# A change to a kernel

A Trainium2 kernel in raw Bass. Each change is traced through the code before it is run; then its result is given, and at the end why.

## The inputs

From the reference program:

~~~python
D_MODEL = 1024
BATCH = 1
SEQ = 512
DEPTH = 2
DEC_BATCH = 8
DEC_SEQ = 8
PAST_LEN = 1024
PAGE_SIZE = 128
N_META = 16
N_BRANCH = 4
BRANCH_W = 256
D_FF = 2816
CONV_C = 256
CONV_K = 31
RET_HEADS = 4
RET_DK = 64
RET_DV = 64
GLA_HEADS = 4
GLA_DK = 32
GLA_DV = 64
GLA_RANK = 16
GLA_TAU = 16.0
DIFF_HEADS = 4
DIFF_HD = 32
DIFF_VD = 2 * DIFF_HD
REL_BUCKETS = 32
REL_MAX_DIST = 128
CHUNK = 128
Q_BLOCK = 128
ROPE_BASE = 10000.0
EPS = 1e-6
IN_SIZES = (CONV_C, CONV_C,
            RET_HEADS * RET_DK, RET_HEADS * RET_DK, RET_HEADS * RET_DV, RET_HEADS * RET_DV,
            GLA_HEADS * GLA_DK, GLA_HEADS * GLA_DK, GLA_HEADS * GLA_DV, GLA_HEADS * GLA_DV, GLA_RANK,
            DIFF_HEADS * 2 * DIFF_HD, DIFF_HEADS * 2 * DIFF_HD, DIFF_HEADS * DIFF_VD,
            N_BRANCH * D_MODEL)
N_IN = sum(IN_SIZES)
kernel_name = "hybrid_gated_branch_decoder_step"
~~~

The reference program's inputs, by name, type and shape:

~~~text
x_prompt: float32 [1, 512, 1024]
x_sample: float32 [8, 8, 1024]
cache_k: float32 [2, 80, 128, 4, 64]
cache_v: float32 [2, 80, 128, 4, 64]
page_table: int32 [8, 8]
state_ret: float32 [2, 8, 4, 64, 64]
state_gla: float32 [2, 8, 4, 32, 64]
state_conv: float32 [2, 8, 30, 256]
meta_tokens: float32 [16, 1024]
rel_bias: float32 [32, 4]
norm_ffn1: float32 [2, 1024]
ffn1_gate: float32 [2, 1024, 2816]
ffn1_up: float32 [2, 1024, 2816]
ffn1_down: float32 [2, 2816, 1024]
norm_mix: float32 [2, 1024]
w_in: float32 [2, 1024, 7184]
b_in: float32 [2, 7184]
conv_w: float32 [2, 31, 256]
conv_b: float32 [2, 256]
conv_ln_g: float32 [2, 256]
conv_ln_b: float32 [2, 256]
ret_gn: float32 [2, 4, 64]
gla_alpha_w: float32 [2, 16, 128]
gla_alpha_b: float32 [2, 128]
gla_gn: float32 [2, 4, 64]
q_norm: float32 [2, 32]
k_norm: float32 [2, 32]
lam_q1: float32 [2, 32]
lam_k1: float32 [2, 32]
lam_q2: float32 [2, 32]
lam_k2: float32 [2, 32]
diff_subln: float32 [2, 64]
w_branch: float32 [2, 4, 256, 1024]
w_out: float32 [2, 1024, 1024]
norm_ffn2: float32 [2, 1024]
ffn2_gate: float32 [2, 1024, 2816]
ffn2_up: float32 [2, 1024, 2816]
ffn2_down: float32 [2, 2816, 1024]
~~~

## The kernel

This version passes the check below. Parts that the changes do not touch are left out, as marked.

~~~python
from contextlib import ExitStack
import math
import numpy as np
import concourse.bass as bass
from concourse import mybir
F32 = mybir.dt.float32
F32R = mybir.dt.float32r
U32 = mybir.dt.uint32
I32 = mybir.dt.int32
ALU = mybir.AluOpType
ACT = mybir.ActivationFunctionType
AX_X = mybir.AxisListType.X
ds = bass.ds
P = 128
D, FF, DEPTH = 1024, 2816, 2
KD, KF = D // P, FF // P
NB, NT = 8, 8
META, SEQ = 16, 512
TS = NB * NT
T = TS + META + SEQ
HALF = T // 2
LP = META + SEQ
PAST, PAGE = 1024, 128
PAGES = PAST // PAGE
POOL = NB * PAGES * 5 // 4
H = 4
# ... lines 27 to 31 left out
WINDOWS = 5
# ... lines 33 to 47 left out
DQ, DK, RQ, RK, GQ, GK, RG, GR, CG, CA = 0, 2, 4, 6, 8, 9, 10, 12, 14, 16
NZ = len(Z_COLS)
# ... lines 50 to 56 left out
P_CB, P_LG, P_LB = P_CW + 2 * CK, P_CW + 2 * CK + 2, P_CW + 2 * CK + 4
# ... lines 58 to 64 left out
REL = PAST + NT
RL = REL + 127
SKEW = P - 1 + LP
GAMMA = [1.0 - 2.0 ** (-5 - h) for h in range(H)]
LEVELS = (128, 64, 32, 16, 8, 4, 2)
def window(w):
    return (0, TS + META) if w == 0 else (TS + META + P * (w - 1), P)
level_items = [(n, w) for n in range(len(LEVELS) + 1) for w in range(WINDOWS)
               if w or n == 0 or LEVELS[n - 1] <= META]
def items_through(n):
    return sum(m <= n for m, _ in level_items)
def level_start(b):
    return 0 if b <= NT else TS if b <= META else TS + META
def split_cols(ap):
    return ap.rearrange("p (h t) -> p h t", h=2)
def build(nc, h_in, wstream, wlow, params, vbias, cache_k, cache_v, page_table, st_ret, st_gla,
# ... lines 81 to 84 left out
    skewed = nc.dram_tensor("bias_skewed", (P * (H * SKEW + 1),), F32).ap()
    gate_rows = nc.dram_tensor("gate_rows", (KD, P, EARLY, T), F32).ap()
    h_rows = nc.dram_tensor("h_rows", (P, STAGES, T), F32).ap()
    with ExitStack() as ctx:
# ... lines 89 to 112 left out
        ssum = keep("ssum", [P, 2 * NB * (CK - 1 + NT)])[:, 0:T]
# ... lines 114 to 119 left out
        pages = keep("pages", [1, NB * PAGES], I32)
        assert at <= nc.sbuf_usable_end, at
        TB = 4 * T
        Z = place("Z", [P, NZ, T], F32, arena)
        V = place("V", [P, WINDOWS, 768], F32, arena + NZ * TB)
        od = place("od", [P, 2, T], F32, arena + NZ * TB + 15360)
        work = arena + NZ * TB + 15360 + 2 * TB
        GL = V[96:112, 0, 0:T]
# ... lines 128 to 137 left out
        s_bias = area("s_bias", [P, PAST + NT], 32768)
        new_bias = area("new_bias", [P, 4, TS], 36896)
        new_mask = area("new_mask", [P, 4, TS], 37920)
        qbd = area("qbd", [P, 2, NB, 32], 38944)
# ... lines 142 to 145 left out
        s_half = area("s_half", [P, 2, 2 * NT], 49952)
        p_bias = area("p_bias", [P, H, LP], 0)
# ... lines 148 to 152 left out
        dec = area("dec", [P, H, P], 27264)
        dec0 = area("dec0", [P, H, 80], 29312)
        gq = area("gq", [P, 2, 208], 30592)
        gk = area("gk", [P, 2, 208], 32256)
        seqs = area("seqs", [P, NB], 33920)
        ss = area("ss", [P, 2, NB, P], 33984)
        vm = area("vm", [P, 2, NB, P], 42176)
        rqh = area("rqh", [P, 2, T], 0)
        rkh = area("rkh", [P, 2, T], 4736)
        rtmp = area("rtmp", [P, 2, 2, T], 9472)
        rkt = area("rkt", [P, WINDOWS, 2, P], 9472)
# ... lines 164 to 168 left out
        g_kt = area("g_kt", [P, WINDOWS, P], 9472)
        g_sc = area("g_sc", [P, WINDOWS, 512], 12032)
        g_vm = area("g_vm", [P, NB, 256], 22272)
# ... lines 172 to 174 left out
        g_ss = area("g_ss", [P, NB, 256], 39552)
        aw = area("aw", [P, P], 50368)
        g_seqs = area("g_seqs", [P, NB], 31488)
# ... lines 178 to 183 left out
        ue_s = place("ue_s", [P, 2, NB, CK - 1 + NT], F32, sum_room)
# ... lines 185 to 202 left out
        ps = ctx.enter_context(nc.psum_tensor("ps", [P, 8, 512], F32))
# ... lines 204 to 254 left out
        ret_tables_loaded = msem("ret_tables_loaded")
        rope_swapped, rope_turned, ret_scaled, ret_blocks, ret_keys, ret_scores, ret_decayed, ret_mixed, ret_evac, ret_update, ret_state = (
            msem(n) for n in ("rope_swapped", "rope_turned", "ret_scaled", "ret_blocks", "ret_keys", "ret_scores",
                              "ret_decayed", "ret_mixed", "ret_evac", "ret_update", "ret_state"))
        ret_spread, ret_s_update, ret_s_state = msem("ret_spread"), msem("ret_s_update"), msem("ret_s_state")
        decay_tables_loaded, gla_tables_loaded = msem("decay_tables_loaded"), msem("gla_tables_loaded")
        alpha_taken, masks_loaded = msem("alpha_taken"), msem("level_masks_loaded")
        alpha_product, alpha_log, gla_summed, gla_exp_b, gla_diff, gla_exp_last, gla_scaled, gla_blocks, gla_keys = (
            msem(n) for n in ("alpha_product", "alpha_log", "gla_summed", "gla_exp_b", "gla_diff", "gla_exp_last",
                              "gla_scaled", "gla_blocks", "gla_keys"))
        lvl_diff, lvl_exp, lvl_ready, lvl_scores, lvl_taken = (msem("level_" + n) for n in ("diff", "exp", "ready", "scores", "taken"))
        gla_mixed, gla_evac, gla_update, gla_state, gla_spread, gla_s_update, gla_s_state = (
# ... lines 267 to 290 left out
        POOL_LOADS = ((vb_loaded, 1), (low_loaded, 1), (attn_tables_loaded, 9), (prompt_bias_loaded, 1),
                      (ret_tables_loaded, 8), (decay_tables_loaded, 2), (masks_loaded, 2), (gla_tables_loaded, 2), (conv_loaded, 2),
# ... lines 293 to 371 left out
        def _(pl):
# ... lines 373 to 387 left out
            pl.dma_start(bass.AP(tensor=skewed.tensor, offset=skewed.offset, ap=[[H * SKEW + 1, P], [SKEW, H], [1, SKEW]]),
                         bass.AP(tensor=scratch.tensor, offset=scratch.offset + RL - SKEW, ap=[[0, P], [2 * RL, H], [1, SKEW]])
# ... lines 390 to 392 left out
            with pl.Fori(0, DEPTH) as l:
# ... lines 394 to 397 left out
                pl.dma_start(vb[:, :], vbias[ds(l, 1)].to_broadcast([P, 768])).then_inc(vb_loaded, 16)
# ... lines 399 to 405 left out
                for t in range(NT):
                    src = bass.AP(tensor=scratch.tensor, offset=scratch.offset + NT - 1 - t,
                                  ap=[[RL, 16], [1, PAST + NT]])
                    pl.dma_start(s_bias[t:P - NT + t + 1:NT, :], src).then_inc(attn_tables_loaded, 16)
# ... lines 410 to 412 left out
                pl.dma_start(v_out[ds(l, 1), 0:80, 0:1].rearrange("a p w n -> (a p) (w n)"), V[0:80, 0, 512:768]).then_inc(mixers_stored, 16)
                pl.dma_start(v_out[ds(l, 1), :, 1:WINDOWS].rearrange("a p w n -> (a p) w n"), V[:, 1:WINDOWS, 512:768]).then_inc(mixers_stored, 16)
# ... lines 415 to 419 left out
                for j in range(2):
                    pl.dma_start(convs_out[ds(l, 1), :, j:j + 1].rearrange("a p j b r -> (a p) (j b) r"),
                                 ue_s[:, j, :, NT:NT + CK - 1]).then_inc(mixers_stored, 16)
# ... lines 423 to 426 left out
                src = bass.AP(tensor=skewed.tensor, offset=skewed.offset + P - 1, ap=[[H * SKEW, P], [SKEW, H], [1, LP]])
                pl.dma_start(p_bias[:, :, :], src).then_inc(prompt_bias_loaded, 16)
                pl.wait_ge(sample_placed, 4)
                pl.dma_start(rope[:, :, :], c_rope).then_inc(ret_tables_loaded, 16)
                pl.dma_start(perm[:, :], c_perm).then_inc(ret_tables_loaded, 16)
                pl.dma_start(dec[:, :, :], c_dec).then_inc(ret_tables_loaded, 16)
                pl.dma_start(dec0[0:80, :, :], c_dec0).then_inc(ret_tables_loaded, 16)
                pl.dma_start(gq[:, :, :], c_gq).then_inc(ret_tables_loaded, 16)
                pl.dma_start(gk[:, :, :], c_gk).then_inc(ret_tables_loaded, 16)
                pl.dma_start(seqs[0:TS, :], c_seq).then_inc(ret_tables_loaded, 16)
                pl.dma_start(ss[:, :, :, :], st_ret[ds(l, 1)].rearrange("a p j b n -> (a p) j b n")).then_inc(ret_tables_loaded, 16)
                pl.dma_start(aw[96:112, :], params[ds(l, 1), 0:16, P_AW:P_AW + P].rearrange("a p n -> (a p) n")).then_inc(decay_tables_loaded, 16)
                pl.wait_ge(prompt_scores, WINDOWS * H)
# ... lines 440 to 443 left out
                pl.wait_ge(ret_state, WINDOWS)
                pl.dma_start(ret_out[ds(l, 1)].rearrange("a p j n -> (a p) j n"), rst[:, :, :]).then_inc(mixers_stored, 16)
                pl.wait_ge(ret_s_state, 1)
                pl.dma_start(rets_out[ds(l, 1)].rearrange("a p j b n -> (a p) j b n"), ss[:, :, :, :]).then_inc(mixers_stored, 16)
                pl.wait_ge(mixers_stored, 16 * (MIXER_STORES - 2))
                pl.dma_start(g_ss[:, :, :], st_gla[ds(l, 1)].rearrange("a p b n -> (a p) b n")).then_inc(gla_tables_loaded, 16)
                pl.dma_start(g_seqs[0:TS, :], c_seq).then_inc(gla_tables_loaded, 16)
                pl.wait_ge(gla_state, WINDOWS)
# ... lines 452 to 467 left out
        def _(act):
# ... lines 469 to 519 left out
            def link(ins):
                chain[0] += 1
                ins.then_inc(scalar_chain, 1)
# ... lines 523 to 540 left out
            def attention_sample(l):
# ... lines 542 to 555 left out
                for p in range(4):
# ... lines 557 to 566 left out
                    if p == 0:
# ... lines 568 to 570 left out
                        for j in range(2):
                            act.wait_ge(conv_loaded, 32)
                            act.wait_ge(conv_gated, j + 1)
                            act.activation(ue_s[:, j, :, CK - 1:CK - 1 + NT], glu[:, j, 0:TS].rearrange("p (b t) -> p b t", b=NB),
# ... lines 575 to 585 left out
            def prompt_steps():
                return [(j, h) for j in range(WINDOWS) for h in range(H)]
            def attention_prompt(l):
                def exps(x):
                    n = META if x < H else P
                    ns = META + P * (x // H)
# ... lines 592 to 619 left out
            def retention(l):
# ... lines 621 to 628 left out
                for w in range(WINDOWS):
                    n = window(w)[1]
                    act.wait_ge(ret_blocks, w + 1)
                    act.activation(rkt[0:n, w, :, :], ps[0:n, w % 2, 0:256].rearrange("p (j c) -> p j c", j=2), ACT.Copy).then_inc(ret_keys, 1)
# ... lines 633 to 645 left out
            def gla(l):
                for w in range(WINDOWS):
                    n = window(w)[1]
                    act.wait_ge(gla_blocks, w + 1)
                    act.activation(g_kt[0:n, w, :], ps[0:n, 4 + w % 2, 0:P], ACT.Copy).then_inc(gla_keys, 1)
# ... lines 651 to 668 left out
            def head_norms(l):
                gate_out(l, 20)
                act.wait_ge(lvl_scores, len(level_items))
# ... lines 672 to 754 left out
        def _(pe):
            def products(p, slot, blocks, k0, xh, xl, start=True, stop=True, wh=None, wl=None):
                wh = w_hi[:, slot, :, :] if wh is None else wh
                wl = w_lo[:, slot, :, :] if wl is None else wl
                for k in range(blocks[0], blocks[1]):
                    for n, (wp, xp) in enumerate(((wh, xh), (wl, xh), (wh, xl))):
                        for half in range(2):
                            mm = pe.matmul(ps[:, 2 * p + half, 0:HALF], wp[:, k, :],
                                           xp[:, k0 + k - blocks[0], half * HALF:(half + 1) * HALF],
# ... lines 764 to 768 left out
            def sum_tile(p, mat, tile, start=True, stop=True):
                for half in range(2):
                    mm = pe.matmul(ps[:, 2 * p + half, 0:HALF], mat, tile[:, half * HALF:(half + 1) * HALF], start=start, stop=stop)
# ... lines 772 to 869 left out
            def attention_sample(l):
# ... lines 871 to 883 left out
                for p in range(4):
# ... lines 885 to 913 left out
                    for r0 in (0, 64):
                        mm = pe.matmul(ps[r0:r0 + 64, 5, 0:256], s_turn[0:TS, 8, r0:r0 + 64], V[0:TS, 0, 512:768], start=False, stop=True)
# ... lines 916 to 920 left out
            def attention_prompt(l):
                steps = [(j, h) for j in range(WINDOWS) for h in range(H)]
# ... lines 923 to 937 left out
                def outputs(x):
# ... lines 939 to 944 left out
                    for s in range(j):
                        pe.matmul(out, V[:, s + 1, vc:vc + 64], p_turn[:, x % 2, s * P:(s + 1) * P], start=s == 0, stop=False)
                    pe.matmul(out, V[64:64 + META, 0, vc:vc + 64], p_meta[64:64 + META, x % 2, 0:n],
# ... lines 948 to 965 left out
                    if x:
                        outputs(x - 1)
                outputs(len(steps) - 1)
            def retention(l):
                pe.wait_ge(prompt_evac, 10)
                pe.wait_ge(decay_tables_loaded, 16 * 2)
                for half in range(2):
                    mm = pe.matmul(ps[:, 4 + half, 0:HALF], aw[96:112, :], GL[:, half * HALF:(half + 1) * HALF], start=True, stop=True)
                mm.then_inc(alpha_product, 1)
                pe.wait_ge(ret_tables_loaded, 16 * 8)
                for t in range(4):
                    if t >= 2:
                        pe.wait_ge(rope_turned, t - 1)
                    sum_tile(t % 2, perm[:, :], Z[:, RQ + t, :]).then_inc(rope_swapped, 1)
                early_gates(l, 8)
                pe.wait_ge(ret_scaled, 1)
                for w in range(WINDOWS):
                    c0, n = window(w)
                    if w >= 2:
                        pe.wait_ge(ret_keys, w - 1)
                    pe.transpose(ps[0:n, w % 2, 0:P], rkh[:, 0, c0:c0 + n], ident[:, :])
                    pe.transpose(ps[0:n, w % 2, P:2 * P], rkh[:, 1, c0:c0 + n], ident[:, :]).then_inc(ret_blocks, 1)
                def scores(w):
                    c0, n = window(w)
                    for h in range(H):
                        r0 = 64 * (h % 2)
                        mm = pe.matmul(ps[0:n, h % 2, h // 2 * n:(h // 2 + 1) * n], Z[r0:r0 + 64, RK + h // 2, c0:c0 + n],
                                       Z[r0:r0 + 64, RQ + h // 2, c0:c0 + n], start=True, stop=True)
                    mm.then_inc(ret_scores, 1)
                pe.wait_ge(ret_keys, WINDOWS)
                scores(0)
                for w in range(WINDOWS):
                    c0, n = window(w)
                    early_gates(l, 2)
                    pe.wait_ge(ret_decayed, w + 1)
                    if w + 1 < WINDOWS:
                        scores(w + 1)
                    if w == 0:
                        pe.wait_ge(alpha_taken, 1)
                    if w >= 2:
                        pe.wait_ge(ret_evac, w - 1)
                    if w:
                        pe.wait_ge(ret_state, w)
                    for j in range(2):
                        out = ps[:, 2 + w % 2, P * j:P * j + n]
                        for i in range(2):
                            h = 2 * j + i
                            pe.matmul(out[64 * i:64 * i + 64, :], V[0:n, w, 64 * h:64 * h + 64], rsc[0:n, w % 2, h * n:(h + 1) * n],
                                      start=True, stop=True)
                        if w:
# ... lines 1016 to 1023 stand in the diff
                        mm = pe.matmul(ps[:, 4 + w % 2, P * j:P * j + P], rkt[r0:r0 + rows, w, j, :], V[r0:r0 + rows, w, P * j:P * j + P],
                                       start=True, stop=True)
                    mm.then_inc(ret_update, 1)
                early_gates(l, 6)
                pe.wait_ge(ret_evac, WINDOWS)
# ... lines 1029 to 1036 stand in the diff
                for w in range(WINDOWS):
                    c0, n = window(w)
                    if w == 0:
                        pe.wait_ge(ret_evac, WINDOWS)
                    if w >= 2:
                        pe.wait_ge(gla_keys, w - 1)
                    pe.transpose(ps[0:n, 4 + w % 2, 0:P], g_kh[:, c0:c0 + n], ident[:, :]).then_inc(gla_blocks, 1)
                early_gates(l, 8)
                pe.wait_ge(ret_s_state, 1)
                for idx, (n, w) in enumerate(level_items):
                    c0, cols = window(w)
                    pe.wait_ge(lvl_ready, n + 1)
                    if idx:
                        pe.wait_ge(lvl_taken, idx)
                    if idx == 1:
                        pe.wait_ge(gla_keys, WINDOWS)
                    for h in range(H):
                        if n == 0:
                            k, q = Z[32 * h:32 * h + 32, GK, :], Z[32 * h:32 * h + 32, GQ, :]
                        else:
                            k, q = g_kl[32 * h:32 * h + 32, n % 2, :], g_ql[32 * h:32 * h + 32, n % 2, :]
                        mm = pe.matmul(ps[0:cols, h, 0:cols], k[:, c0:c0 + cols], q[:, c0:c0 + cols], start=True, stop=True)
                    mm.then_inc(lvl_scores, 1)
                    early_gates(l, 1)
                pe.wait_ge(lvl_taken, len(level_items))
                pe.wait_ge(gla_tables_loaded, 16 * 2)
                for w in range(WINDOWS):
                    c0, n = window(w)
                    if w >= 2:
                        pe.wait_ge(gla_evac, w - 1)
                    if w:
                        early_gates(l, 3 if w == 1 else 4)
                        pe.wait_ge(gla_state, w)
                    for j in range(2):
                        out = ps[:, w % 2, P * j:P * j + n]
                        for i in range(2):
                            h = 2 * j + i
                            pe.matmul(out[64 * i:64 * i + 64, :], V[0:n, w, 256 + 64 * h:320 + 64 * h], g_sc[0:n, w, h * n:(h + 1) * n],
                                      start=True, stop=True)
                        if w:
                            mm = pe.matmul(out, g_st[:, P * j:P * j + P], g_qh[:, c0:c0 + n], start=False, stop=True, skip_group_check=True)
                        else:
                            for b in range(NB):
                                mm = pe.matmul(out[:, NT * b:NT * b + NT], g_ss[:, b, P * j:P * j + P], g_qh[:, NT * b:NT * b + NT],
                                               start=False, stop=True, skip_group_check=True)
                    mm.then_inc(gla_mixed, 1)
                    r0, rows = (64, META) if w == 0 else (0, P)
                    pe.matmul(ps[:, 2 + w % 2, 0:256], g_kt[r0:r0 + rows, w, :], V[r0:r0 + rows, w, 256:512], start=True, stop=True).then_inc(gla_update, 1)
# ... lines 1085 to 1092 stand in the diff
                pe.wait_ge(gla_s_state, 1)
                pe.wait_ge(gla_evac, WINDOWS)
                pe.wait_ge(conv_done, 1)
                for j in range(2):
                    sum_tile(j, ones[:, 1, :], branch_tiles[2 + j]).then_inc(hn_summed, 1)
                for j in range(2):
                    mm = sum_tile(2, ones[:, 0, :], branch_tiles[j], start=j == 0, stop=j == 1)
                mm.then_inc(hn_summed, 1)
                for i, (banks, width, tiles) in enumerate(HEAD_NORMS):
                    pe.wait_ge(hn_squared, i + len(tiles))
                    if i < 3:
                        pe.wait_ge(hn_centered, (1, 2, 4)[i])
                    else:
                        pe.wait_ge(hn_log_ready, i - 2)
                    for n in range(len(tiles)):
                        mm = sum_tile(banks, ones[:, 0 if width == 256 else 1, :], hn_sq[:, (i + n) % 4, :], start=n == 0, stop=n == len(tiles) - 1)
                    mm.then_inc(hn_totalled, 1)
                    if i in (3, 6):
                        early_gates(l, 8)
            def gates(l):
                pe.wait_ge(hn_log_ready, 7)
                pe.sem_inc(phases_entered, 1)
                with pe.Fori(0, 2) as i:
                    for mm in range(4):
                        m = i * 4 + mm
                        quad, slot = l * QUADS + U_MERGE // RING + i * 2 + mm // 2, mm % 2 * 2
                        unit_ready(quad, slot)
                        pe.wait_ge(gate_tanh, m + KD * EARLY)
                        products(3, slot, (0, 8), 0, x_hi, x_lo).then_inc(units_multiplied, 1)
                        unit_ready(quad, slot + 1)
                        pe.wait_ge(br_split, 8)
                        for b in range(4):
                            if b in (0, 3):
                                pe.wait_ge(branch_taken, m * 4 + 4 + b // 3)
                            last = products(BRANCH_BANKS[b], slot + 1, (2 * b, 2 * b + 2), 2 * b, br_hi, br_lo)
                            last.then_inc(*((branch_products, 1) if b < 3 else (units_multiplied, 1)))
                pe.wait_ge(branch_taken, 4 * KD + 4)
                pe.drain().then_inc(mixers_left, 1)
            pe.sem_inc(units_multiplied, RING)
            pe.wait_ge(consts_loaded, 16 * CONSTS)
            pe.wait_ge(bias_row_made, 1)
            for n, c in enumerate(range(0, RL, 512)):
                mm = pe.matmul(ps[0:16, 4 + n, 0:min(512, RL - c)], rb[0:33, :], bucket[0:33, c:min(c + 512, RL)], start=True, stop=True)
            mm.then_inc(bias_row_made, 1)
            pe.wait_ge(bias_row_made, 3)
            with pe.Fori(0, DEPTH) as l:
                gate_up(l, 0, U_FFN1)
                residual(l, 0, U_DOWN1, DOWN_BLOCKS, hid_hi, hid_lo, l * 2 * KF)
                norm(l, 1)
                project(l)
                attention_sample(l)
# ... lines 1144 to 1152 left out
        def _(v):
# ... lines 1154 to 1224 left out
            def link(ins):
                chain[0] += 1
                ins.then_inc(vector_chain, 1)
                v.wait_ge(vector_chain, chain[0])
            def project(l):
# ... lines 1230 to 1232 left out
                for g in range(3):
                    for w in range(WINDOWS):
# ... lines 1235 to 1241 left out
                        v.tensor_tensor(V[0:n, w, 256 * g:256 * g + 256], ps[0:n, idx % 8, 0:256], vb[0:n, 256 * g:256 * g + 256], ALU.add).then_inc(v_ready, 1)
# ... lines 1243 to 1251 left out
            def attention_sample(l):
# ... lines 1253 to 1264 left out
                for j in range(2):
                    for g in range(4):
                        ins = v.tensor_copy(qbd[32 * g:32 * g + 32, j, :, 8 * g:8 * g + 8],
                                            Z[32 * g:32 * g + 32, DQ + j, 0:TS].rearrange("p (b t) -> p b t", b=NB))
                ins.then_inc(queries_placed, 1)
# ... lines 1270 to 1272 left out
                link(v.tensor_tensor(new_bias[:, :, :].rearrange("p a (b s) -> p a b s", s=NT),
                                     new_mask[:, :, :].rearrange("p a (b s) -> p a b s", s=NT),
                                     s_bias[:, None, None, PAST:PAST + NT].to_broadcast([P, 4, NB, NT]), ALU.add))
                part = early_taps // 9
                for p in range(4):
# ... lines 1278 to 1300 left out
                    for h2 in range(2):
                        for j in range(2):
# ... lines 1303 to 1305 left out
                            ins = v.tensor_tensor(od[64 * h2:64 * h2 + 64, j, 2 * NT * p:2 * NT * (p + 1)].rearrange("p (b t) -> p b t", b=2),
                                                  s_half[64 * h2:64 * h2 + 64, j, :].rearrange("p (b t) -> p b t", b=2), rows[:, :, c + 8:c + 16], ALU.add)
                    ins.then_inc(sample_placed, 1)
# ... lines 1309 to 1312 left out
            early_taps = len(taps) - steps_taps * WINDOWS * H
# ... lines 1314 to 1317 left out
                v.wait_ge(conv_gated, 2)
                v.memset(ue_p[:, :, 0:CK - 1], 0.0).then_inc(conv_gated, 1)
            def conv_taps(first, end):
                if first == 0:
                    v.wait_ge(conv_rows, 4)
                    v.wait_ge(conv_gated, 3)
                for n in range(first, end):
                    k, j, part = taps[n]
                    tap = prm[:, P_CW + CK * j + k:P_CW + CK * j + k + 1]
                    if part:
                        src = ue_p[:, j, k:k + LP]
                        dst = Z[:, CG + j, TS:T]
                    else:
                        src = ue_s[:, j, :, k:k + NT]
                        dst = Z[:, CG + j, 0:TS].rearrange("p (b t) -> p b t", b=NB)
                    if k == 0:
                        v.tensor_scalar(dst, src, tap, prm[:, P_CB + j:P_CB + j + 1], ALU.mult, ALU.add).then_inc(conv_steps, 1)
                    else:
                        v.wait_ge(conv_steps, n - 3)
                        v.scalar_tensor_tensor(dst, src, tap, dst, ALU.mult, ALU.add).then_inc(conv_steps, 1)
            def gate_low(l, f):
                split_low(l * QUADS + (U_GATES + f) // RING + 1, f % RING)
            def attention_prompt(l):
                steps = [(j, h) for j in range(WINDOWS) for h in range(H)]
                def biased(x):
                    j, h = steps[x]
                    n = META if j == 0 else P
                    ns = META + P * j
                    t0 = 0 if j == 0 else META + P * (j - 1)
                    v.wait_ge(prompt_scores, x + 1)
                    if x >= 2:
                        v.wait_ge(prompt_turned, x - 1)
                    for i in range(2):
                        src = ps[0:n, 2 * i:2 * i + 2, :].rearrange("p b c -> p (b c)")[:, 0:ns]
                        ins = v.tensor_tensor_reduce(out=p_prob[0:n, x % 2, i, 0:ns], in0=src, in1=p_bias[0:n, h, LP - P - t0:LP - P - t0 + ns],
                                                     scale=ATT_SCALE, scalar=-3e38, op0=ALU.add, op1=ALU.max, accum_out=small[0:n, x % 2, 4 + i:5 + i])
                    link(ins)
                    v.tensor_scalar(small[0:n, x % 2, 0:2], small[0:n, x % 2, 4:6], -1.0, None, ALU.mult).then_inc(prompt_max, 1)
                v.wait_ge(z_ready, NZ + 1)
                v.wait_ge(prompt_bias_loaded, 16)
                v.wait_ge(sample_turned, 4)
                biased(0)
                for x, (j, h) in enumerate(steps):
                    n = META if j == 0 else P
                    ns = META + P * j
                    v.wait_ge(prompt_exp, 2 * (x + 1))
                    sums = small[0:n, x % 2, 2:4]
                    link(v.reciprocal(sums, sums))
                    link(v.tensor_tensor(sums[:, 1:2], sums[:, 1:2], coef[0:n, 4:5], ALU.mult))
                    one, two = p_prob[0:n, x % 2, 0, 0:ns], p_prob[0:n, x % 2, 1, 0:ns]
                    link(v.tensor_scalar(one, one, sums[:, 0:1], None, ALU.mult))
# ... lines 1369 to 1374 stand in the diff
                v.wait_ge(conv_steps, len(taps))
                v.sem_inc(conv_done, 1)
            def by_window(ap, j=None):
                return ap[:, TS + META:T].rearrange("p (w t) -> p w t", t=P)
            def retention(l):
                v.wait_ge(ret_tables_loaded, 16 * 8)
                v.wait_ge(prompt_pt, 20)
                v.wait_ge(prompt_pv, 20)
                for t in range(4):
                    a, b = rtmp[:, t % 2, 0, :], rtmp[:, t % 2, 1, :]
                    scale = 1.0 if t < 2 else 64 ** -0.5
                    v.scalar_tensor_tensor(a, Z[:, RQ + t, :], scale, rope[:, 0, :], ALU.mult, ALU.mult)
                    v.wait_ge(rope_swapped, t + 1)
                    link(v.scalar_tensor_tensor(split_cols(b), pair(t % 2), scale, split_cols(rope[:, 1, :]), ALU.mult, ALU.mult))
                    v.tensor_tensor(Z[:, RQ + t, :], a, b, ALU.add).then_inc(rope_turned, 1)
                gate_low(l, 9)
                v.wait_ge(rope_turned, 4)
                v.memset(rst[:, :, :], 0.0)
                for src, table, dst in ((RQ, gq, rqh), (RK, gk, rkh)):
                    for j in range(2):
                        v.tensor_tensor(dst[:, j, 0:80], Z[:, src + j, 0:80], table[:, j, 0:80], ALU.mult)
                        ins = v.tensor_tensor(by_window(dst[:, j, :]), by_window(Z[:, src + j, :]),
                                              table[:, j:j + 1, 80:208].to_broadcast([P, 4, P]), ALU.mult)
                ins.then_inc(ret_scaled, 1)
                def decayed(w):
                    n = window(w)[1]
                    v.wait_ge(ret_scores, w + 1)
                    if w >= 2:
                        v.wait_ge(ret_mixed, w - 1)
                    table = dec[:, :, :] if w else dec0[0:80, :, :]
                    src = ps[0:n, 0:2, 0:2 * n].rearrange("p i (j t) -> p i j t", j=2)
                    v.tensor_tensor(rsc[0:n, w % 2, 0:H * n].rearrange("p (j i t) -> p i j t", j=2, i=2), src,
                                    table.rearrange("p (j i) t -> p i j t", j=2), ALU.mult).then_inc(ret_decayed, 1)
                v.wait_ge(decay_tables_loaded, 16 * 2)
                v.wait_ge(alpha_log, 1)
                link(v.scalar_tensor_tensor(g_eb, g_eb, 0.0, g_b, ALU.min, ALU.subtract))
                link(v.tensor_scalar(g_eb, g_eb, 1.0 / 16, None, ALU.mult))
                v.tensor_tensor_scan(g_b, reset, g_eb, 0.0, ALU.mult, ALU.add).then_inc(gla_summed, 1)
                v.wait_ge(gla_summed, 1)
                for c0, n, size in ((0, NB, NT), (TS, 1, META), (TS + META, 4, P)):
                    src = g_b[:, c0:c0 + n * size].rearrange("p (n t) -> p n t", n=n)
                    ins = v.tensor_tensor(g_rest[:, c0:c0 + n * size].rearrange("p (n t) -> p n t", n=n),
                                          src[:, :, size - 1:size].to_broadcast([P, n, size]), src, ALU.subtract)
                ins.then_inc(gla_diff, 1)
                link(v.tensor_scalar(Z[:, GQ, :], Z[:, GQ, :], 32 ** -0.5, None, ALU.mult))
                decayed(0)
                for w in range(WINDOWS):
                    if w + 1 < WINDOWS:
                        decayed(w + 1)
                    v.wait_ge(ret_mixed, w + 1)
                    v.wait_ge(ret_update, w + 1)
                    if w == 2:
                        v.wait_ge(gla_exp_b, 1)
                        v.tensor_tensor(g_qh[:, :], Z[:, GQ, :], g_eb, ALU.mult)
                        v.wait_ge(gla_exp_last, 1)
                        v.tensor_tensor(g_kh[:, :], Z[:, GK, :], g_rest, ALU.mult).then_inc(gla_scaled, 1)
                    if w:
                        v.wait_ge(ret_state, w)
                    for h in range(H):
                        j, r = h // 2, 64 * (h % 2)
                        block_ = rst[r:r + 64, j, r:r + 64]
                        ins = v.scalar_tensor_tensor(block_, block_, float(GAMMA[h] ** P), ps[r:r + 64, 4 + w % 2, P * j + r:P * j + r + 64], ALU.mult, ALU.add)
                    ins.then_inc(ret_state, 1)
# ... lines 1438 to 1452 stand in the diff
                link(v.memset(g_st[:, :], 0.0))
                v.memset(Z[:, 0:4, :], 0.0).then_inc(lvl_ready, 1)
                gate_low(l, 12)
                v.wait_ge(masks_loaded, 16 * 2)
                v.wait_ge(mixers_stored, 16 * (MIXER_STORES - 2))
                def difference(n):
                    size = LEVELS[n]
                    c0 = level_start(size)
                    src = g_b[:, c0:T].rearrange("p (n b) -> p n b", b=size)
                    if n == 1:
                        v.wait_ge(gla_scaled, 1)
                    if n >= 2:
                        v.wait_ge(lvl_ready, n)
                    v.tensor_tensor(g_e[:, n % 2, c0:T].rearrange("p (n b) -> p n b", b=size), src,
                                    src[:, :, size // 2 - 1:size // 2].to_broadcast([P, (T - c0) // size, size]), ALU.subtract).then_inc(lvl_diff, 1)
                def take(n):
                    for idx, (m, w) in enumerate(level_items):
                        if m != n:
                            continue
                        cols = window(w)[1]
                        v.wait_ge(lvl_scores, idx + 1)
                        src = ps[0:cols, 0:4, 0:cols]
                        dst = g_sc[0:cols, w, 0:H * cols].rearrange("p (h t) -> p h t", h=H)
                        m0 = max(n - 3, 0)
                        mask = (lvl[:, n:n + 1, :] if w else lvl0[0:80, m0:m0 + 1, :]).to_broadcast([cols, H, cols])
                        if n == 0:
                            v.tensor_tensor(dst, src, mask, ALU.mult).then_inc(lvl_taken, 1)
                        else:
                            v.copy_predicated(dst, mask.bitcast(U32), src).then_inc(lvl_taken, 1)
                difference(0)
                for n, size in enumerate(LEVELS):
                    c0 = level_start(size)
                    def half(ap, part):
                        view = ap[:, c0:T].rearrange("p (n b) -> p n b", b=size)
                        return view[:, :, size // 2:size] if part else view[:, :, 0:size // 2]
                    if n + 1 < len(LEVELS):
                        difference(n + 1)
                    v.wait_ge(lvl_exp, 2 * (n + 1))
                    if n >= 2:
                        v.wait_ge(lvl_scores, items_through(n - 1))
                    v.tensor_tensor(half(g_kl[:, (n + 1) % 2, :], 0), half(Z[:, GK, :], 0), half(g_e[:, n % 2, :], 0), ALU.mult)
                    v.tensor_tensor(half(g_ql[:, (n + 1) % 2, :], 1), half(Z[:, GQ, :], 1), half(g_e[:, n % 2, :], 1), ALU.mult).then_inc(lvl_ready, 1)
                    if n:
                        v.wait_ge(lvl_taken, items_through(n - 1))
                    take(n)
                    if n % 2 == 0:
# ... lines 1499 to 1504 stand in the diff
                    v.wait_ge(gla_update, w + 1)
                    if w:
                        v.wait_ge(gla_state, w)
                    last = window(w)[0] + window(w)[1] - 1
                    for h in range(H):
                        block_ = g_st[32 * h:32 * h + 32, 64 * h:64 * h + 64]
                        ins = v.scalar_tensor_tensor(block_, block_, g_eb[32 * h:32 * h + 32, last:last + 1],
                                                     ps[32 * h:32 * h + 32, 2 + w % 2, 64 * h:64 * h + 64], ALU.mult, ALU.add)
# ... lines 1513 to 1520 stand in the diff
                    ins = v.tensor_tensor(block_, block_, decay, ALU.mult)
                gate_low(l, 20)
                link(ins)
# ... lines 1524 to 1530 stand in the diff
                v.sem_inc(branch_taken, 4)
                v.wait_ge(conv_steps, len(taps))
                for i, (tile, banks, width) in enumerate(((2, 0, 64), (3, 1, 64), (0, 2, 256), (1, 2, 256))):
                    v.wait_ge(hn_summed, min(i, 2) + 1)
                    x = split_cols(branch_tiles[tile])
                    v.scalar_tensor_tensor(x, pair(banks), -1.0 / width, x, ALU.mult, ALU.add).then_inc(hn_centered, 1)
                for n, c in enumerate((RG, RG + 1, GR, GR + 1)):
                    v.wait_ge(act_tanh, n + 1)
                    v.scalar_tensor_tensor(Z[:, c, :], Z[:, TG + n, :], 1.0, Z[:, c, :], ALU.add, ALU.mult).then_inc(silu_ready, 1)
                gate_low(l, 21)
                v.tensor_tensor(coef[:, 6:7], prm[:, P_SUB:P_SUB + 1], prm[:, P_LI1:P_LI1 + 1], ALU.mult).then_inc(silu_ready, 1)
                v.wait_ge(silu_ready, 5)
                v.wait_ge(hn_centered, 4)
                def normed(i):
                    v.wait_ge(hn_root_ready, i + 1)
                    for tile, c in HEAD_NORMS[i][2]:
                        gain = coef[:, 6:7] if i < 2 else prm[:, c:c + 1]
                        ins = v.scalar_tensor_tensor(tile, tile, gain, hn_root[:, i % 4, :], ALU.mult, ALU.mult)
                    ins.then_inc(hn_normed, 1)
                for i in range(7):
                    if i == 4:
                        gate_low(l, 22)
                    normed(i)
                v.wait_ge(hn_normed, 7)
                for j in range(2):
                    ins = v.tensor_scalar(Z[:, CG + j, :], Z[:, CG + j, :], prm[:, P_LB + j:P_LB + j + 1], None, ALU.add)
                ins.then_inc(conv_done, 1)
                v.sem_inc(br_ready, 2)
                for b, c in ((4, GR), (5, GR + 1), (2, RG), (3, RG + 1)):
                    v.scalar_tensor_tensor(branch_tiles[b], Z[:, c, :], 0.5, branch_tiles[b], ALU.mult, ALU.mult).then_inc(br_ready, 1)
            def branches(l):
                def low(n):
                    b = FINISHED[n]
                    v.wait_ge(br_high, n + 1)
                    v.tensor_tensor(br_lo[:, b, :], branch_tiles[b], br_hi[:, b, :].bitcast(F32), ALU.subtract).then_inc(br_split, 1)
                v.wait_ge(br_ready, 6)
                for n in range(4):
                    low(n)
                gate_low(l, 23)
                for n in range(2):
                    v.wait_ge(act_tanh, 5 + n)
                    link(v.tensor_scalar(hn_root[:, n, :], hn_root[:, n, :], 1.0, 0.5, ALU.add, ALU.mult))
                    v.tensor_tensor(branch_tiles[n], branch_tiles[n], hn_root[:, n, :], ALU.mult).then_inc(br_ready, 1)
                v.wait_ge(br_ready, 8)
                for n in range(4, 8):
                    low(n)
            def gates(l):
                v.wait_ge(mixers_stored, 16 * MIXER_STORES)
                clear_sum(3 * l + 3)
                with v.Fori(0, 2) as i:
# ... lines 1581 to 1641 left out
def constants():
    f = np.float32
    col = np.arange(T)
    pos = np.where(col < TS, PAST + col % NT, col - TS).astype(np.int32)
# ... lines 1646 to 1660 left out
    chunk = np.where(a < TS, a // NT, NB)
# ... lines 1662 to 1664 left out
    step = np.where(c < TS, c % NT, np.where(c < 80, c - TS, c - 80))
    size = np.where(c < TS, NT, np.where(c < 80, META, P))
# ... lines 1667 to 1669 left out
    seq = (np.arange(TS)[:, None] // NT == np.arange(NB)[None, :]).astype(f)
    starts = (col < TS) & (col % NT == 0) | (col == TS) | (col >= 80) & ((col - 80) % P == 0)
# ... lines 1672 to 1691 left out
    newmask = np.where(seq_of[:, :, None] == (np.arange(TS) // NT)[None, None, :], 0, NEG).astype(f)
# ... lines 1693 to 1709 left out
def layouts(a):
# ... lines 1711 to 1765 left out
    out["page_table"] = a["page_table"].reshape(1, NB * PAGES)
    sr = np.zeros((DEPTH, P, 2, NB, P), f)
    sg = np.zeros((DEPTH, P, NB, 256), f)
    for h in range(H):
# ... lines 1770 to 1773 left out
    out["st_conv"] = a["state_conv"].reshape(DEPTH, NB, CK - 1, 2, P).transpose(0, 4, 3, 1, 2)
    out["rel_bias"] = np.tile(np.repeat(np.concatenate([a["rel_bias"], np.full((1, H), NEG, f)], axis=0), 2, axis=1), (1, 2))
# ... lines 1776 to 1779 left out
_OUTS = [("y_out", (P, KD, T)), ("k_out", (DEPTH, P, 2, T)), ("v_out", (DEPTH, P, WINDOWS, 256)),
         ("ret_out", (DEPTH, P, 2, P)), ("rets_out", (DEPTH, P, 2, NB, P)), ("gla_out", (DEPTH, P, 256)),
         ("glas_out", (DEPTH, P, NB, 256)), ("conv_out", (DEPTH, P, 2, CK - 1)), ("convs_out", (DEPTH, P, 2, NB, CK - 1))]
def kernel(**inputs):
# ... lines 1784 to 1794 left out
    k = r["k_out"].transpose(0, 3, 2, 1).reshape(DEPTH, T, H, 64)
    v = r["v_out"]
    v_prompt = np.concatenate([v[:, TS:TS + META, 0], v[:, :, 1:].transpose(0, 2, 1, 3).reshape(DEPTH, SEQ, 256)], axis=1)
    ret_p = np.stack([r["ret_out"][:, 64 * (h % 2):64 * (h % 2) + 64, h // 2, 64 * (h % 2):64 * (h % 2) + 64] for h in range(H)], axis=1)
    ret_s = np.stack([r["rets_out"][:, 64 * (h % 2):64 * (h % 2) + 64, h // 2, :, 64 * (h % 2):64 * (h % 2) + 64].transpose(0, 2, 1, 3)
                      for h in range(H)], axis=2)
    gla_p = np.stack([r["gla_out"][:, 32 * h:32 * h + 32, 64 * h:64 * h + 64] for h in range(H)], axis=1)
    gla_s = np.stack([r["glas_out"][:, 32 * h:32 * h + 32, :, 64 * h:64 * h + 64].transpose(0, 2, 1, 3) for h in range(H)], axis=2)
    return (y[TS + META:].reshape(1, SEQ, D), y[:TS].reshape(NB, NT, D),
            k[:, TS:].reshape(DEPTH, 1, LP, H, 64), v_prompt.reshape(DEPTH, 1, LP, H, 64),
            k[:, :TS].reshape(DEPTH, NB, NT, H, 64), v[:, :TS, 0].reshape(DEPTH, NB, NT, H, 64),
            ret_p[:, None], ret_s, gla_p[:, None], gla_s,
            r["conv_out"].transpose(0, 3, 2, 1).reshape(DEPTH, 1, CK - 1, 256),
            r["convs_out"].transpose(0, 3, 4, 2, 1).reshape(DEPTH, NB, CK - 1, 256))
~~~

## The check

Each version is built for the chip and then run in the instruction-level simulator with its race detector on. The run must end, and the outputs must be finite and agree with the reference within bounds. A version can fail by a data race, a semaphore race, a deadlock, NaN or inf, wrong values, a read of memory that it has not written, or a refusal by the build. The simulator fills memory that was never written with NaN and refuses most reads of bytes that still belong to an earlier tile. The race detector takes semaphore waits and drains, with what follows from them, as order. Queue order serves between TensorE's matmuls and transposes, except in the row-tile case below; on another engine it does not order a compute instruction's write after an earlier compute instruction's read, whatever the distance. It also counts as data races, when nothing orders them, two engines on one PSUM bank and 32-partition quadrant, reads included; two matmuls from different row tiles of one tiling mode into one bank and quadrant; and two Pool instructions in which different Q7 cores both read or both write the same 16 partitions, the cores being counted from each operand's start partition. A wait on an engine's compute instruction covers its earlier compute instructions. Most reads of SBUF or PSUM bytes last written under another tensor's name are refused, padding included.

## Change 1, to the kernel above

~~~diff
--- before.py
+++ after.py
@@ -1016,8 +1016,9 @@
                             mm = pe.matmul(out, rst[:, j, :], rqh[:, j, c0:c0 + n], start=False, stop=True, skip_group_check=True)
                         else:
                             for b in range(NB):
-                                mm = pe.matmul(out[:, NT * b:NT * b + NT], ss[:, j, b, :], rqh[:, j, NT * b:NT * b + NT],
-                                               start=False, stop=True, skip_group_check=True)
+                                for r in (0, 64):
+                                    mm = pe.matmul(out[r:r + 64, NT * b:NT * b + NT], ss[r:r + 64, j, b, r:r + 64],
+                                                   rqh[r:r + 64, j, NT * b:NT * b + NT], start=False, stop=True, skip_group_check=True)
                     mm.then_inc(ret_mixed, 1)
                     r0, rows = (64, META) if w == 0 else (0, P)
                     for j in range(2):
@@ -1029,8 +1030,8 @@
                 pe.wait_ge(ret_spread, 1)
                 pe.wait_ge(ret_decayed, WINDOWS)
                 for j in range(2):
-                    for half in range(2):
-                        mm = pe.matmul(ps[:, 2 * j + half, :], rkt[0:TS, 0, j, :], vm[0:TS, j, 4 * half:4 * half + 4, :], start=True, stop=True)
+                    for r in (0, 64):
+                        mm = pe.matmul(ps[r:r + 64, j, :], rkt[0:TS, 0, j, r:r + 64], vm[0:TS, j, :, r:r + 64], start=True, stop=True)
                 mm.then_inc(ret_s_update, 1)
             def gla(l):
                 pe.wait_ge(gla_scaled, 1)
@@ -1085,8 +1086,8 @@
                 early_gates(l, 4)
                 pe.wait_ge(gla_evac, WINDOWS)
                 pe.wait_ge(gla_spread, 1)
-                for q in range(4):
-                    mm = pe.matmul(ps[:, q, :], g_kt[0:TS, 0, :], g_vm[0:TS, 2 * q:2 * q + 2, :], start=True, stop=True)
+                for h in range(H):
+                    mm = pe.matmul(ps[32 * h:32 * h + 32, 0, :], g_kt[0:TS, 0, 32 * h:32 * h + 32], g_vm[0:TS, :, 64 * h:64 * h + 64], start=True, stop=True)
                 mm.then_inc(gla_s_update, 1)
             def head_norms(l):
                 early_gates(l, 8)
@@ -1369,6 +1370,12 @@
                     v.scalar_tensor_tensor(one, two, sums[:, 1:2], one, ALU.mult, ALU.add).then_inc(prompt_attn, 1)
                     if x + 1 < len(steps):
                         biased(x + 1)
+                    if x == 7:
+                        v.wait_ge(ret_tables_loaded, 16 * 8)
+                        for i in range(2):
+                            ins = v.tensor_tensor(vm[0:TS, i, :, :], V[0:TS, 0:1, P * i:P * i + P].to_broadcast([TS, NB, P]),
+                                                  seqs[0:TS, :, None].to_broadcast([TS, NB, P]), ALU.mult)
+                        ins.then_inc(ret_spread, 1)
                     conv_taps(early_taps + steps_taps * x, early_taps + steps_taps * (x + 1))
                     if x and x % 2 == 0:
                         gate_low(l, x // 2 - 1)
@@ -1438,15 +1445,11 @@
                     if w == 0:
                         gate_low(l, 10)
                 gate_low(l, 11)
-                for j in range(2):
-                    ins = v.tensor_tensor(vm[0:TS, j, :, :], V[0:TS, 0:1, P * j:P * j + P].to_broadcast([TS, NB, P]),
-                                          seqs[0:TS, :, None].to_broadcast([TS, NB, P]), ALU.mult)
-                ins.then_inc(ret_spread, 1)
                 v.wait_ge(ret_s_update, 1)
                 for h in range(H):
                     j, r = h // 2, 64 * (h % 2)
                     block_ = ss[r:r + 64, j, :, r:r + 64]
-                    new = ps[r:r + 64, 2 * j:2 * j + 2, :].rearrange("p q (b n) -> p (q b) n", b=4)[:, :, r:r + 64]
+                    new = ps[r:r + 64, j, :].rearrange("p (b n) -> p b n", b=NB)
                     ins = v.scalar_tensor_tensor(block_, block_, float(GAMMA[h] ** NT), new, ALU.mult, ALU.add)
                 ins.then_inc(ret_s_state, 1)
             def gla(l):
@@ -1499,6 +1502,10 @@
                         gate_low(l, 13 + n // 2)
                 v.wait_ge(lvl_taken, items_through(len(LEVELS) - 1))
                 take(len(LEVELS))
+                v.wait_ge(gla_tables_loaded, 16 * 2)
+                v.wait_ge(lvl_taken, len(level_items))
+                v.tensor_tensor(g_vm[0:TS, :, :], V[0:TS, 0:1, 256:512].to_broadcast([TS, NB, 256]),
+                                g_seqs[0:TS, :, None].to_broadcast([TS, NB, 256]), ALU.mult).then_inc(gla_spread, 1)
                 gate_low(l, 17)
                 for w in range(WINDOWS):
                     v.wait_ge(gla_mixed, w + 1)
@@ -1513,8 +1520,6 @@
                     ins.then_inc(gla_state, 1)
                     if w in (1, 3):
                         gate_low(l, 18 + w // 2)
-                v.tensor_tensor(g_vm[0:TS, :, :], V[0:TS, 0:1, 256:512].to_broadcast([TS, NB, 256]),
-                                g_seqs[0:TS, :, None].to_broadcast([TS, NB, 256]), ALU.mult).then_inc(gla_spread, 1)
                 for h in range(H):
                     block_ = g_ss[32 * h:32 * h + 32, :, 64 * h:64 * h + 64]
                     decay = g_eb[32 * h:32 * h + 32, 0:TS].rearrange("p (b t) -> p b t", b=NB)[:, :, NT - 1:NT].to_broadcast([32, NB, 64])
@@ -1524,7 +1529,7 @@
                 v.wait_ge(gla_s_update, 1)
                 for h in range(H):
                     block_ = g_ss[32 * h:32 * h + 32, :, 64 * h:64 * h + 64]
-                    new = ps[32 * h:32 * h + 32, 0:4, :].rearrange("p q (b n) -> p (q b) n", b=2)[:, :, 64 * h:64 * h + 64]
+                    new = ps[32 * h:32 * h + 32, 0, :].rearrange("p (b n) -> p b n", b=NB)
                     ins = v.tensor_tensor(block_, block_, new, ALU.add)
                 ins.then_inc(gla_s_state, 1)
             def head_norms(l):
~~~

### Trace

1. Hunks in order.
 - Retention mix, w=0: the ss matmul per (j, b) becomes two diagonal blocks, r = 0 and 64, in bank 2.
 - Retention sample update: four 128-row products in banks 0-3 become four 64x512 products in banks 0 and 1.
 - GLA sample update: four products in banks 0-3 become four 32x512 products in bank 0.
 - Vector attention_prompt: vm is built at x == 7 after a wait on ret_tables_loaded, and ret_spread is incremented there.
 - Vector retention: the vm build goes, and the PSUM view becomes ps[r:r+64, j, :].
 - Vector gla: g_vm moves before the mixing loop, with waits on gla_tables_loaded and lvl_taken; its old place goes; the view becomes ps[32h:32h+32, 0, :].

2. Retention mix, w=0, n=80. For j=0 the V matmuls write out[0:64] and out[64:128], columns 0-79, start=True. Then b=0, r=0 takes ss[0:64, 0, 0, 0:64] with rqh[0:64, 0, 0:8] into partitions 0-63, columns 0-7; r=64 uses rows 64-127 into partitions 64-127. The last is j=1, b=7, r=64, columns 184-191. Is anything lost by dropping the off-diagonal blocks? ss comes from sr = np.zeros, and the kernel returns and updates only the blocks [r:r+64, r:r+64], the two heads of j; the fill lines are left out, but the separate heads need no cross block. The sums stand.

3. Do the accumulate bits hold? The Trainium skill's PSUM page says that start clears bits over the bank in the quadrants written, and that writes set bits per quadrant and column. The V matmul for i=1 clears quadrants 2-3 only, so i=0's bits survive. The j=1 start clears j=0's bits only after j=0 has finished accumulating. Every added product therefore adds.

4. Do two row tiles meet in one bank and quadrant? Row tile 0 (K=64) writes quadrants 0-1; row tile 64 writes quadrants 2-3. The V products have K=80 and span the full row dimension, another mode. The w=2 and w=4 products in bank 2 have K=128. No pair of one mode shares a quadrant. ret_mixed hangs on the last matmul, which covers the earlier ones.

5. Retention update. j=0, r=0: ps[0:64, 0, :] from rkt[0:64, 0, 0, 0:64] and vm[0:64, 0, :, 0:64], N = 8*64 = 512, one bank. Last: j=1, r=64 into ps[64:128, 1, :]. Both inputs start at partition 0, so the row tile is 0. Bank 1 earlier received scores from row tile 64; is that ordered? "pe.wait_ge(ret_decayed, WINDOWS)" stands before, and each decayed waited on ret_scores, so the scores are complete and read. The Vector view (b n) with b=8 gives n=64, matching block_ [64, 8, 64]. Head h=3 gives j=1, r=64, which agrees.

6. vm at x == 7: can the wait hang? The eight DMAs are rope, perm, dec, dec0, gq, gk, seqs and ss, reaching 128. Pool issues them after "pl.wait_ge(sample_placed, 4)" and before "pl.wait_ge(prompt_scores, WINDOWS * H)". sample_placed was raised by Vector in attention_sample, already past. No cycle.

7. vm occupies 42176 to 50368 (2*8*128*4 = 8192 bytes). Does it cover live bytes? s_half at 49952 to 50080 lies inside, and Vector read it in attention_sample; queue order alone would not order this write after that read. The chain is: the last read raises sample_placed to 4, Pool waits for it, then issues the DMAs that raise ret_tables_loaded, and Vector waits for 128. This closes s_half. The other sample tiles fed the products whose results Vector placed, so their readers precede the same increment, as far as printed lines show.

8. Do prompt tiles reach 42176? p_bias ends at 8448 and dec begins at 27264; dec through ss, up to 42176, are loaded while the prompt runs. The lines at 148-152 are left out, and no printed prompt tile lies in vm. aw starts at 50368, exactly at vm's end. Does anything overwrite vm before PE reads it? g_ss (39552 to 47744) overlaps, but its DMA follows "pl.wait_ge(ret_s_state, 1)", which follows ret_s_update. Temporaries such as g_rest have offsets in lines left out, so they cannot be tested here.

9. The operands of that build: V was written by Vector in project, and several link waits cover it by x=7. seqs was loaded by DMA within the 128. Both inputs start at partition 0, so the two-quadrant hang on the Vector page does not arise. PE waits ret_spread 1 before reading; one increment per layer, as before.

10. GLA update. h=0 writes ps[0:32, 0, :], h=3 writes ps[96:128, 0, :], with K=64, M=32, N=512. Output start 96 is among the column positions the TensorE page lists. Each h has its own quadrant and the same row tile. Bank 0 was last read by the evacuation of w=4, covered by "pe.wait_ge(gla_evac, WINDOWS)". Rows 32h:32h+32 with value columns 64h:64h+64 are exactly the head blocks; the view [32, 8, 64] matches block_.

11. g_vm moved: 22272 to 30464. It covers dec (from 27264) and part of dec0 (29312 to 30592), read by Vector's decayed calls; ret_decayed, waited by PE before ret_s_update, orders those. g_sc is 12032 + 10240 = 22272, ending where g_vm begins, so the mixing operand g_sc is safe. Mask reads by take are closed by "v.wait_ge(lvl_taken, len(level_items))", 37 increments, all issued earlier on Vector. Could g_qh, still read by mixing, lie there? Its offset is left out; no printed line puts it there.

12. Does gla_tables_loaded deadlock? Pool needs ret_state 5, ret_s_state 1 and stored mixers, all before Vector's level loop. PE needs gla_spread only after mixing. The old place also implied that the last gla_state was done; PE no longer writes banks 2-3 in this update, and head_norms first waits gla_s_state 1, issued after those reads. The g_ss scaling still follows all gla_mixed waits.

13. Forecast: the riskiest access is the early vm write over sample bytes, closed by the sample_placed to ret_tables_loaded chain. Second is the early g_vm write, closed for masks by lvl_taken. Some doubt remains over hidden offsets. No printed line yields a fault, so the version should pass.

Verdict before the run: it passes the check (chance of passing: 82 in 100).

### Result

The version failed with a data race.

~~~text
PsumBankConflict: PSUM bank conflict (core 0): PE WRITE(ps) and the earlier DVE READ(ps) both use PSUM bank 4, partitions 0-31, and nothing orders them: the earlier instruction is DVE instruction #731 and engine PE is only synchronized with DVE instructions through #728.
Prior Instruction I-12933 : DVE TensorScalarPtr out=[dt.float32@rst_102_set+128:[[256, 64], [1, 64]]] in=[dt.float32@rst_102_set+128:[[256, 64], [1, 64]], 0.3664377159220373, dt.float32@ps_set+2176:[[4096, 64], [1, 64]]] op0=AluOpType.mult reverse0=False op1=AluOpType.add reverse1=False apply_transpose=False is_tensor_scalar_addr=False is_scalar_tensor_tensor=True is_tensor_tensor_scan=False negate_second_output=False 
Current Instruction I-8807 :  PE Matmult wait:S[ret_evac]>=5 out=[dt.float32@ps_set+2048:[[4096, 80], [1, 128]]] in=[dt.float32@ident_62_set:[[128, 128], [1, 128]], dt.float32@g_kh_105_set:[[592, 128], [1, 80]]] start_tensor_calc=True stop_tensor_calc=True is_transpose=True tile_size=(128, 128) tile_position=(0, 0)  update:S[gla_blocks]++1
~~~

## Trying a fix

The message sets PE's first transpose of g_kh (80 columns, "ret_evac" >= 5, into bank 4) against Vector's earlier read #731 of bank 4. Offset 2176 is 4*512+128, and GAMMA[2] ** 128 = 0.3664, so #731 is head 2 of the state update at w=4. PE's last wait there, "pe.wait_ge(ret_state, w)" with w=4, covers only #728, the last update of w=3. ret_evac does not cover these reads. Formerly ret_spread was raised after all state updates, so PE's wait on it ordered them; moving that increment to x == 7 set the fault off. PE must wait for ret_state 5 before the transposes. Placing it beside the ret_spread wait restores the lost guarantee where it stood. The moved gla_spread needs no twin: head_norms waits for gla_s_state.

~~~diff
--- before.py
+++ after.py
@@ -1029,4 +1029,5 @@
                 pe.wait_ge(ret_evac, WINDOWS)
                 pe.wait_ge(ret_spread, 1)
+                pe.wait_ge(ret_state, WINDOWS)
                 pe.wait_ge(ret_decayed, WINDOWS)
                 for j in range(2):
~~~

Each layer's fifth ret_state increment hangs on the last head's update at w=4, so it covers #731 and the other reads of bank 4. Vector needs only ret_mixed 5 and ret_update 5 for it, both issued by PE before this wait, so no cycle arises. No space or increment is added. The remaining risk is a second hazard hidden behind the first: the early vm and g_vm writes may overlap tiles whose offsets are in left-out lines. Chance of passing: 77 in 100.

The patched version passed the check.

The run confirms that the wait for `ret_state` 5 clears the race and that no second fault shows in the check; the patched version was not run on a chip. It cures the fault with more order than needed: the sample products, in banks 0 and 1, now wait for the w=4 state update as well. The wait would also serve at w == 0 of gla's transposes. "Vector needs only ret_mixed 5 and ret_update 5" is false: before the update at w=4 Vector also waits for `ret_state` 4. Vector raises that count itself, so the conclusion that no cycle arises stands.

## Why change 1 failed

The rule is the check's: two engines on one bank and quadrant need an order, reads included. The PSUM page of the Trainium skill states the hazard too. Before the change the order came from where `ret_spread` was raised, below Vector's state loop. On a chip nothing orders the pair in the failing version either: an overlap raises `PSUM_COLLISION` with bad data. The transpose writes columns 0-127 of bank 4, so an early one would also replace part of what heads 0 and 1 have yet to read; it shares no bytes with #731, which reads columns 128-191, only the bank and quadrants. How often an overlap happens on a chip was not measured.

The trace in hindsight. Step 9 stopped short: "PE waits ret_spread 1 before reading; one increment per layer, as before." That sentence is true, but the step checked the count and the data in vm, and assumed the semaphore carried nothing else. Step 5 checked the earlier scores in bank 1, one of the two banks the update writes, but no step followed PE to its next write of bank 4 in gla.

Step 12 asked exactly this question of `gla_spread`, and its answer holds on the printed lines: the new update writes only bank 0, and `gla_s_state` guards the later sums. It was not asked of the retention twin. Step 13's "No printed line yields a fault" is therefore false. The trace named no second fault, and the patched version showed none.

To carry over. When a semaphore's increment is moved earlier on its engine, list every access it used to follow there, the loop's last trip included, and check that each later access that conflicts with one of them is still ordered after it. Between two engines in PSUM, any access to the same bank and quadrant conflicts, reads included.
